# A change to a kernel

A Trainium2 kernel in raw Bass. Each change is traced through the code before it is run; then its result is given, and at the end why.

## The inputs

From the reference program:

~~~python
D_MODEL = 1024
BATCH = 1
SEQ = 512
DEPTH = 1
CHUNK = 64
N_LEFT_CHUNKS = 8
BAND = (N_LEFT_CHUNKS + 1) * CHUNK
A_HEADS = 8
A_HEAD_DIM = 64
A_WIDTH = A_HEADS * A_HEAD_DIM
REL_CLIP = 256
B_HEADS = 8
B_HEAD_DIM = 64
B_WIDTH = B_HEADS * B_HEAD_DIM
IDX_HEADS = 8
IDX_DIM = 32
TOPK_MAX = 256
Q_BLOCK = 128
ROPE_THETA = 500000.0
ROT_DIM_B = B_HEAD_DIM // 4
ROT_DIM_IDX = IDX_DIM // 4
EPS = 1e-6
NEG = -1e30
SPLIT_SIZES = (
    A_WIDTH, A_WIDTH, A_WIDTH, A_WIDTH,
    B_WIDTH, B_HEAD_DIM, B_HEAD_DIM, B_WIDTH,
    IDX_HEADS * IDX_DIM, IDX_DIM, IDX_HEADS,
    D_MODEL, D_MODEL,
)
IN_WIDTH = sum(SPLIT_SIZES)
DEPTH_2 = 2
N_MIXERS = 2
N_A_LAYERS = (DEPTH_2 + 1) // 2
N_B_LAYERS = DEPTH_2 // 2
HG_HEADS = 6
HG_KDIM = 128
HG_VDIM = 128
HG_CHUNK = 64
HG_F = HG_HEADS * HG_KDIM
HG_V = HG_HEADS * HG_VDIM
MLA_HEADS = 6
MLA_Q_LORA = 384
MLA_KV_LORA = 256
MLA_NOPE = 128
MLA_ROPE = 64
MLA_QK = MLA_NOPE + MLA_ROPE
MLA_VDIM = 128
ROPE_THETA_2 = 10000.0
MIX_W = 768
def setup_inputs(seed=0):
    out = dict(first_inputs(seed))
    for name, value in second_inputs(seed + 1).items():
        if name != "x":
            out[name + "_2"] = value
    return out
def setup_inputs(seed=0):
    import zlib
    import numpy as np
    out = dict(_drawn_inputs(seed))
    spreads = {}
    factors = {'norm_gain': 3.452,
     'b_merge': 8.0,
     'rel_bias': 5.569,
     'mix_norm_g_2': 3.402,
     'ffn_norm_g_2': 2.84,
     'mem_norm_g_2': 8.0,
     'mem_q_norm_g_2': 8.0,
     'mem_k_norm_g_2': 8.0,
     'conv_b_2': 2.913,
     'hg_lb_logits_2': 2.902,
     'hg_out_norm_g_2': 4.622,
     'mla_qa_norm_g_2': 8.0,
     'mla_kva_norm_g_2': 8.0,
     'mla_q_norm_g_2': 8.0,
     'mla_k_norm_g_2': 8.0}
    for name, (base, spread) in spreads.items():
        noise = np.random.default_rng([zlib.crc32(name.encode()), seed]).standard_normal(out[name].shape)
        drawn = base * np.exp(spread * noise) if base else spread * noise
        out[name] = __import__('jax').numpy.asarray(drawn.astype(out[name].dtype))
    for name, factor in factors.items():
        out[name] = (out[name] * factor).astype(out[name].dtype)
    return out
~~~

## The kernel

This version passes the check below. Parts that the changes do not touch are left out, as marked.

~~~python
import itertools
from contextlib import ExitStack
import numpy as np
import concourse.bass as bass
from concourse import mybir
F32 = mybir.dt.float32
F32R = mybir.dt.float32r
I32 = mybir.dt.int32
I8 = mybir.dt.int8
ALU = mybir.AluOpType
ACT = mybir.ActivationFunctionType
P = 128
TOK = 512
# ... lines 14 to 22 left out
DH = 64
NHEAD = 8
IDXH = 8
IDXD = 32
# ... lines 27 to 46 left out
        self.slabs, self.banks, self.kts, self.empties = slabs, banks, kts, empties
# ... lines 48 to 50 left out
def plan_stream():
    jobs, emptied, place, before, n, u, at_ = {}, [], [], [], 0, 0, 0
    count = {"act": 0, "dve": 0}
    latest = {}
    def add(name, nslab, nbank, kts, who, among=(0, 1, 2, 3)):
# ... lines 56 to 58 left out
        for _ in range(nbank):
# ... lines 60 to 62 left out
            at_ = at_ % len(among) + 1
# ... lines 64 to 77 left out
    at_ = 0
    for k in range(KD):
        add(f"za{k}", 1, 1, KD, "act", (2, 4))
    at_ = 0
# ... lines 82 to 99 left out
    at_ = 0
# ... lines 101 to 104 left out
    at_ = 0
# ... lines 106 to 129 left out
    at_ = 0
    add("uv1", 1, NT, 2, "act", (4, 3, 0, 1))
    at_ = 0
    ffn(1)
    return jobs, emptied, place, before, n
JOBS, EMPTIED, PLACE, BEFORE, NSLAB = plan_stream()
NSLAB = -(-(NSLAB + SPLIT) // RING) * RING
# ... lines 137 to 160 left out
SCALED = [f"{g}{k}" for g in ("ga", "gb", "za", "zb") for k in range(KD if g[0] == "z" else 4)]
# ... lines 162 to 173 left out
def build(nc, stream, xt_in, memt_in, pars, convp, consts, rope_tabs, toep, masks8, resets, cz_in, pos_in, out):
    with ExitStack() as ctx:
        BASE = 16512
        KB = 1024
        def at(name, shape, kb, dt=F32):
            return nc.alloc_sbuf_tensor_at(name, shape, dt, offset=BASE + int(kb * KB))
        def bank(name):
            return ctx.enter_context(nc.psum_tensor(name, [P, TOK], F32))
        def sem(name):
            return ctx.enter_context(nc.semaphore(name))
        X = at("X", [P, KD, TOK], 0)
        XH = at("XH", [P, KD, TOK], 16, F32R)
        XL = at("XL", [P, KD, TOK], 32, F32R)
# ... lines 187 to 194 stand in the diff
        CW = at("CW", [P, 2, FF, 8], 88)
        SB = at("SB", [P, 2, TOK], 90)
        PB = at("PB", [P, 3, TOK], 94)
        PT = at("PT", [P, 2, TOK], 100)
        SQ = at("SQ", [P, 2, TOK], 104)
        RS = at("RS", [P, TOK], 108)
        TMP = at("TMP", [P, 2, TOK], 110)
# ... lines 202 to 206 left out
        A0 = 115
# ... lines 208 to 210 left out
        QB = at("QB", [P, 4, TOK], A0 + 24)
# ... lines 212 to 214 left out
        IQ = at("IQ", [P, 2, TOK], A0 + 48)
        IK = at("IK", [P, TOK], A0 + 52)
        COSI = at("COSI", [P, TOK], A0 + 54)
        SINI = at("SINI", [P, TOK], A0 + 56)
        KBT = at("KBT", [P, TOK], A0 + 58)
        COSB = at("COSB", [P, TOK], A0 + 60)
        SINB = at("SINB", [P, TOK], A0 + 62)
        VB = at("VB", [P, NT, DH], A0 + 64)
# ... lines 223 to 228 stand in the diff
        YBH = at("YBH", [P, 4, TOK], A0 + 24, F32R)
        MH = at("MH", [P, KD, TOK], A0 + 32, F32R)
# ... lines 231 to 241 left out
        HB = at("HB", [P, HG, TOK], A0 + 0)
# ... lines 243 to 247 left out
        MSK = at("MSK", [P, 7 * DH + P], A0 + 72, I8)
        MSKI = at("MSKI", [P, 7 * DH + P], A0 + 76, I32)
# ... lines 250 to 260 left out
        QR = at("QR", [P, 3, TOK], A0 + 32)
# ... lines 262 to 266 left out
        ANG = at("ANG", [P, 3, TOK], A0 + 0)
# ... lines 268 to 273 left out
        COSM = at("COSM", [P, TOK], A0 + 80)
        SINM = at("SINM", [P, TOK], A0 + 82)
        POSI = at("POSI", [P, TOK], A0 + 84, I32)
        KPR = at("KPR", [P, TOK], A0 + 60)
        YLM = at("YLM", [P, 2, TOK], A0 + 68, F32R)
        HALF = [slice(0, DH), slice(DH, P)]
# ... lines 280 to 282 left out
        DBS = ctx.enter_context(nc.psum_tensor("DB", [P, 4, TOK], F32))
        SC = [bank(f"SC{i}") for i in range(2)]
# ... lines 285 to 291 stand in the diff
        SUMS_AT = {"mk": (SC[0], 0), "qm0": (SC[0], 16), "hoa": (TB, 16), "hob": (TB, 32), "hoc": (TB, 40),
                   "qm1": (OB, 12), "qn": (SC[0], 28), "kn": (SC[0], 52)}
# ... lines 294 to 314 left out
        act_emptied = sem("act_emptied")
# ... lines 316 to 349 left out
        vb_turned = sem("vb_turned")
# ... lines 351 to 355 left out
        sum_made = sem("sum_made")
        x_back = sem("x_back")
# ... lines 358 to 363 stand in the diff
        iacc_done = sem("iacc_done")
        qk_done = sem("qk_done")
# ... lines 366 to 482 left out
        for name, it in (("ab", list(steps_a()) + list(steps_b())), ("m0", list(steps_m(0))),
# ... lines 484 to 493 left out
            for s in it:
                if name == "lm":
                    s["left"] = {3: 12, 5: 15}.get(s["grp"], 0) if s["kind"] == "l" else 13 * s["grp"]
# ... lines 497 to 502 left out
        def _(sp):
# ... lines 504 to 508 left out
            sp.dma_start(CONST[:, :, :], consts).then_inc(consts_in, 16)
            for j in range(2, RING):
                sp.dma_start(RAW[:, j, :], stream[j]).then_inc(raw_in[j], 16)
            for i, t in enumerate((COSI, SINI, COSB, SINB)):
# ... lines 513 to 520 left out
            for m in range(KD):
                sp.wait_ge(dve_emptied, EMPTIED[JOBS[f"dn1{m}"].banks[0]][1])
# ... lines 523 to 525 left out
        def _(pool):
# ... lines 527 to 531 left out
            def lows(first, end):
# ... lines 533 to 535 left out
                with pool.Fori(a, b) as it:
                    for j in range(RING):
# ... lines 538 to 543 stand in the diff
            pool.wait_ge(decays_ready, 1)
            pool.wait_ge(exp_done, segments["m0"][-1][1]["g"] + 1)
# ... lines 546 to 568 left out
            for half, made, done in ((slice(0, SLAB // 2), hi_half, lo_half), (slice(SLAB // 2, SLAB), hi_done, lo_done)):
                pool.wait_ge(made, 1 if made is hi_half else n + 1)
                nc.gpsimd.tensor_tensor(WL[:, n % SPLIT, half], RAW[:, n % RING, half],
                                        WH[:, n % SPLIT, half].bitcast(F32), ALU.subtract).then_inc(done, 1)
# ... lines 573 to 575 left out
        def _(pe):
            mm = nc.tensor.matmul
            def wait_empty(u):
                if BEFORE[u] is not None:
                    who, c = EMPTIED[BEFORE[u]]
                    pe.wait_ge(act_emptied if who == "act" else dve_emptied, c)
# ... lines 582 to 584 left out
            def feature_tiles(name, hi, lo, n=TOK, xready=None, inputs=None):
                job = JOBS[name]
                u = job.banks[0]
# ... lines 588 to 609 left out
            def packed_tiles(name, operands):
# ... lines 611 to 614 left out
                for a, (hi, lo) in enumerate(operands):
                    wait_empty(job.banks[a])
# ... lines 617 to 629 left out
            def token_tiles(name, hi, lo, n, tiles=NT, xready=None):
                job = JOBS[name]
                per = job.kts // len(job.slabs)
                for j, sl in enumerate(job.slabs):
                    pe.wait_ge(lo_done, sl + 1)
                    s = sl % SPLIT
                    for kk in range(per):
# ... lines 637 to 639 left out
                        for t in range(tiles):
                            if k == 0:
                                wait_empty(job.banks[t])
# ... lines 643 to 665 left out
            def norm_sum(q, n=TOK):
                pe.wait_ge(acc_done, ACC[q] + (KD - 1 if q in SQB else 1))
                if q == 3:
                    sum_cols(SC[0][:, 4:8], TMP[:, 1, 0:n], ONES[:, 0:1]).then_inc(ss_done, 1)
                else:
                    sum_cols(SC[0], PB[:, 0 if q in SQB else 2, 0:n], ONES[:, 0:1]).then_inc(ss_done, 1)
            def norm_spread(q, n=TOK):
                pe.wait_ge(rs_ready, rooted(q) + 1)
                if q == 3:
                    spread(OB, TMP[:, 0, 0:n]).then_inc(rs_spread, 1)
                else:
                    spread(SC[1], RS[:, 0:n]).then_inc(rs_spread, 1)
            def attention(seg, banks_read, beside=None, pieces=lambda k: 2 * (k >= 2), third=(), turned=()):
# ... lines 679 to 681 left out
                for k in range(n + 3):
                    if k < n:
# ... lines 684 to 690 left out
                        for a in range(len(pair[0]["qk"])):
                            for s in pair:
                                if s["kind"] == "m1" and s is pair[1]:
                                    pe.wait_ge(qk_done, s["g"])
                                last = mm(s["score"][:, 0:s["w"]], *s["qk"][a], start=(a == 0), stop=(a == len(s["qk"]) - 1))
                                if a == len(s["qk"]) - 1:
                                    last.then_inc(qk_done, 1)
                    for _ in range(pieces(k) if beside is not None else 0):
                        next(beside, None)
                    if k >= 3:
# ... lines 701 to 706 left out
                        for t in range(nv):
                            for e, s in enumerate(pair):
                                last = mm(s["o"], s["v"][t], pt[:, e, P * t:P * t + P], start=(t == 0), stop=(t == nv - 1))
                        last.then_inc(pv_done, 1)
                    if 2 <= k < n + 2:
# ... lines 712 to 715 left out
                        for wait in turned if k == 2 else ():
                            pe.wait_ge(*wait)
                        for e, s in enumerate(pair):
                            pe.wait_ge(nrm_done, s["g"] + 1)
                            for t in range(s["w"] // P):
                                last = nc.tensor.transpose(tb[:, e, P * t:P * t + P], PROB[s["g"] % 4][:, P * t:P * t + P], IDENT)
# ... lines 722 to 730 stand in the diff
                q0, names, m, nt = GROUPS[group]
                bank_, c0 = SUMS_AT[group]
                idxs = HEADS[names[a]][1]
                c = c0 + m * nt * a
                o, idx = bank_[:, c:c + m * nt], idxs[part]
                mat = BONES[:, 0:P:DH] if m == 2 else ONES[:, 0:1]
                sq = (TMP[:, int(names[a][2]) % 2, :] if group[:2] == "ho" else square_at(idx))[:, 0:P * nt]
                pe.wait_ge(hs_sq, idx + 1)
                if group == "qn":
                    o = bank_[:, c0 + 8 * (a // 2) + (a % 2) * (part == 0):c0 + 8 * (a // 2) + 8]
                    mat = BONES[:, 0:P:DH] if part else mat
                    sum_cols(o, sq, mat, part == 1 and a == 0, part == 0 and a == MLH - 1, 2).then_inc(hs_ss, 1)
                else:
                    sum_cols(o, sq, mat, part == 0, part == len(idxs) - 1).then_inc(hs_ss, 1)
            def head_spread(name, bank_=None):
# ... lines 746 to 751 left out
                src = HB[:, int(name[2]), :] if group[:2] == "ho" else RH[q % 2]
                if group == "mk":
                    c = slice(MEM * (q % 2), MEM * (q % 2) + MEM)
                    bank_, src = (SC[1], OB)[q // 2][:, c], RH[q // 2][:, c]
                spread(bank_ if bank_ is not None else (SC[1], OB)[q % 2], src[:, 0:n]).then_inc(hs_rb, 1)
            pe.wait_ge(zeros_set, 1)
            for _ in range(5):
                mm(OB[:, :], PT[:, 0, 0:P], PT[:, 0, :], start=True, stop=True)
            feature_job("vbiw", xh, xl, xready=0)
            feature_job("iq0", xh, xl)
            pe.wait_ge(consts_in, 16)
            norm_sum(0)
            pe.wait_ge(*emptied("vbiw"))
            for t in range(NT):
                last = nc.tensor.transpose(TB[:, 128 * t:128 * t + 72], SQ[0:72, 1, P * t:P * t + P], IDENT[0:72, 0:72])
            last.then_inc(vb_turned, 1)
# ... lines 768 to 783 stand in the diff
                    if n:
                        pe.wait_ge(irelu_done, n)
                    for h in range(4):
                        r = slice(IDXD * h, IDXD * h + IDXD)
                        mm(LOGIT[h][:, 0:P * (i + 1)], IQ[r, four, P * i:P * i + P], IK[r, 0:P * (i + 1)],
                           start=True, stop=True).then_inc(ilog_done, 1)
                        n += 1
                    feature_job(fill[n // 4 - 1], xh, xl)
            token_job("va", xh, xl, 512)
# ... lines 793 to 801 stand in the diff
            gates = itertools.chain(*(feature_tiles(k, xh, xl) for k in [f"za{k}" for k in range(KD)] + ["zb0"]))
            attention(segments["ab"], [], gates, lambda k: 2 if k < 32 else 1, turned=[emptied("gb3"), (roped, 8)])
# ... lines 804 to 835 left out
            feature_job("qm00", xh, xl, inputs=lambda j: emptied(f"o1_{j}", dve_emptied))
# ... lines 837 to 895 left out
            def output_spread(a):
                pe.wait_ge(*((ho_out, 4), (ho_out, 5), emptied("hg4", dve_emptied), (lv_cp, 59), (lv_cp, 60), (ho_out, 6))[a])
# ... lines 898 to 903 left out
            for h in range(HG):
                tiles = GATE_AT.get(h, [1, 2, 3, 4, 5, 7, 7, 8])
                for l in range(10):
                    if l:
                        level(h, l)
                    if h and l == 6:
                        if h == 1:
                            pe.wait_ge(*emptied("hg0", dve_emptied))
# ... lines 912 to 997 left out
            sum_cols(OB[:, 4:8], SQ[:, 0, :], ONES[:, 0:1]).then_inc(lat_ss, 1)
            feature_job("cq0", xh, xl)
            pe.wait_ge(kpe_sq, 1)
            sum_cols(SC[0][:, 76:80], PB[:, 2, :], BONES[:, 0:1]).then_inc(kpe_ss, 1)
# ... lines 1002 to 1011 left out
            pe.wait_ge(*emptied("ckv1", dve_emptied))
            packed_job("ukn0", [ckv] * 4)
            pe.wait_ge(lat_acc, 2)
            sum_cols(OB[:, 8:12], PB[:, 0, :], ONES[:, 0:1]).then_inc(lat_ss, 1)
# ... lines 1016 to 1021 left out
            pe.wait_ge(*emptied("cq2", dve_emptied))
# ... lines 1023 to 1053 left out
            pe.wait_ge(roped, 12)
# ... lines 1055 to 1067 left out
        def _(act):
# ... lines 1069 to 1082 left out
            def evac(name, dst, func=ACT.Copy, t=0, width=TOK, **kw):
                job_ready(name)
                A(dst, DB[JOBS[name].bank(t)][:, 0:width], func, **kw).then_inc(act_emptied, 1)
            def norm_squares(ni, src, ready, n=TOK, tiles=range(KD)):
                for k in tiles:
# ... lines 1088 to 1090 left out
                    A(SQ[:, k % 2, 0:n] if k else PB[:, 0, 0:n], src(k), ACT.Square).then_inc(sq_done, 1)
# ... lines 1092 to 1109 left out
            def head_square(idx, src, n=TOK):
# ... lines 1111 to 1116 left out
                A(square_at(idx)[:, 0:n], src, ACT.Square).then_inc(hs_sq, 1)
# ... lines 1118 to 1126 left out
            def attention(seg, after=None, ending=None, outputs=False):
# ... lines 1128 to 1133 left out
                for k in range(n + 1):
                    if k == n and ending is not None:
                        ending()
                    if k < n:
                        for s in seg[k]:
# ... lines 1139 to 1142 left out
                            A(PROB[g % 4][:, 0:s["w"]], SHIFT[g % 4][:, 0:s["w"]], ACT.Exp, scale=s.get("rq", -1.0),
                              bias=ST[:, g % 4:g % 4 + 1], accum_out=ST[:, 8 + g % 4:9 + g % 4]).then_inc(exp_done, 1)
                            if after is not None:
# ... lines 1146 to 1152 left out
                        A(pt, tb, ACT.Copy).then_inc(pt_done, 1)
                    if outputs and k >= 2:
# ... lines 1155 to 1160 stand in the diff
            act.wait_ge(one_set, 1)
            A(ST[:, 30:31], ST[:, 31:32], ACT.Sqrt)
# ... lines 1163 to 1173 left out
            A(SQ[0:72, 1, :], DB[JOBS["vbiw"].bank()][0:72, :], ACT.Copy).then_inc(act_emptied, 1)
            norm_std(0)
            evac("iq0", IQ[:, 0, :])
            act.wait_ge(lb_e, 1)
            A(LBC[:, 0:18], LBC[:, 0:18], ACT.Exp).then_inc(lb_e, 1)
            act.wait_ge(vb_turned, 1)
            turned = TB[:, :].rearrange("p (t n) -> p t n", n=P)
            act.wait_ge(col_ready, 1)
            for t in range(NT):
                A(IW[:, t, :], turned[:, t, DH:DH + IDXH], ACT.Identity, scale=ST[:, 20 + t:21 + t])
# ... lines 1184 to 1191 stand in the diff
            for i in range(1, NT):
                w = P * (i + 1)
# ... lines 1194 to 1203 left out
            act.wait_ge(roped, 4)
            for p in range(2):
                act.dma_start(TP[:, p, :, :], toep[p]).then_inc(toep_in[p], 16)
            for t in range(NT):
# ... lines 1208 to 1213 stand in the diff
                evac(name, *args, **kw)
            for k in range(4):
                scaled_evac(f"ga{k}", GA[:, k, :], ACT.Silu)
            for k in range(4):
                scaled_evac(f"gb{k}", GB[:, k, :], ACT.Silu)
            def next_bias(s):
                done, at_ = divmod(s["g"] // 2 - 5, 4)
                if s is segments["ab"][s["g"] // 2][0] and at_ == 0 and done >= 0:
# ... lines 1222 to 1226 left out
            act.wait_ge(act_emptied, EMPTIED[JOBS["za7"].banks[0]][1])
# ... lines 1228 to 1254 left out
            def memory_values(l):
                job_ready(f"mv{l}")
                for t in range(2):
                    A(MVT[l][:, t, :], DB[JOBS[f"mv{l}"].bank(t)][:, 0:MEM], ACT.Identity, scale=ST[:, 28 + t:29 + t]
                      ).then_inc(act_emptied, 1)
            def memory_squares(l):
                for k in range(2):
                    act.wait_ge(dve_emptied, EMPTIED[JOBS[f"mk{l}{k}"].banks[0]][1])
# ... lines 1263 to 1276 left out
            act.wait_ge(act_emptied, EMPTIED[JOBS["qm01"].banks[0]][1])
            for k in range(2):
                head_square(HEADS[f"qm0{k}"][1][0], QM[:, k, :])
            for k in range(HG):
# ... lines 1281 to 1287 left out
                A(HK[:, k, :], b[:, :], ACT.Sigmoid, scale=-1.0).then_inc(act_emptied, 1)
            for k in range(HG):
                act.wait_ge(act_emptied, EMPTIED[JOBS[f"hf{k}"].banks[0]][1])
                A(HB[:, k, :], HB[:, k, :], ACT.Ln, scale=LBC[:, 30 + k:31 + k], bias=LBC[:, 24 + k:25 + k]).then_inc(hf_ln, 1)
            for k in range(HG):
                split_past(f"hq{k}")
                act.wait_ge(rscaled, HG + k + 1)
                A(HQ[:, k, :], DB[JOBS[f"hq{k}"].bank()], ACT.Silu).then_inc(act_emptied, 1)
# ... lines 1296 to 1299 left out
            def values(k, tiles=range(NT)):
                for t in tiles:
                    A(HV[:, t, 384 * k:384 * k + 384], DB[JOBS[f"hv{k}"].bank(t)][:, 0:384], ACT.Identity,
                      scale=ST[:, 24 + t:25 + t]).then_inc(act_emptied, 1)
# ... lines 1304 to 1322 left out
            act.wait_ge(act_emptied, EMPTIED[JOBS["hv1"].banks[1]][1])
# ... lines 1324 to 1326 left out
            def head_out(h):
                act.wait_ge(ho_mm, h + 1)
                A(HQ[:, h, :], OB[:, :], ACT.Copy).then_inc(ho_out, 1)
# ... lines 1330 to 1332 left out
            def square(use, src):
                if use >= 2:
                    act.wait_ge(hs_ss, HEADS[f"ho{use - 2}"][1][0] + 1)
                A(TMP[:, use % 2, :], src, ACT.Square).then_inc(hs_sq, 1)
# ... lines 1337 to 1376 left out
            def high_in_halves(name):
# ... lines 1378 to 1381 left out
                for half, made in ((slice(0, SLAB // 2), hi_half), (slice(SLAB // 2, SLAB), hi_done)):
                    A(WH[:, n % SPLIT, half], RAW[:, n % RING, half], ACT.Copy).then_inc(made, 1)
                split_next[0] = n + 1
            high_in_halves("wo02")
            def tail(l, ni):
# ... lines 1387 to 1392 left out
                with act.Fori(0, FF // 2) as it:
                    for jj in range(2):
# ... lines 1395 to 1403 left out
                        act.wait_ge(dve_emptied, it * 4 + (EMPTIED[u0 + 2 * jj][1]))
# ... lines 1405 to 1420 left out
            def evacuated(name, t=0):
                act.wait_ge(act_emptied, EMPTIED[JOBS[name].banks[t]][1])
# ... lines 1423 to 1459 left out
            for k in range(3):
# ... lines 1461 to 1463 left out
                A(QR[:, k, :], b[:, :], ACT.Identity, scale=col("qn", 1)).then_inc(act_emptied, 1)
# ... lines 1465 to 1481 left out
            def head_values(k):
                act.wait_ge(slab_used, JOBS[f"uv{k}"].done)
                for t in range(NT):
                    A(MV[:, t, 384 * k:384 * k + 384], DB[JOBS[f"uv{k}"].bank(t)][:, 0:384], ACT.Identity,
                      scale=VSCALE[:, t:t + 1]).then_inc(act_emptied, 1)
# ... lines 1487 to 1491 left out
            def last_values(s):
                if s is segments["lm"][0][1]:
                    head_values(1)
                if s is segments["lm"][2][1]:
# ... lines 1496 to 1499 left out
        def _(dve):
            V = nc.vector
            chain = [0]
            def link(ins):
                chain[0] += 1
                ins.then_inc(dve_chain, 1)
                dve.wait_ge(dve_chain, chain[0])
# ... lines 1507 to 1522 left out
            def first_out(name, dst, scale=1.0):
                dve.wait_ge(slab_used, JOBS[name].done)
                V.scalar_tensor_tensor(dst, DB[JOBS[name].bank()], scale, ROOT0[:, :], ALU.mult, ALU.mult).then_inc(dve_emptied, 1)
            def split_out(hi, lo, src, signal=None):
                link(V.tensor_copy(hi, src))
                last = V.tensor_tensor(lo, src, hi.bitcast(F32), ALU.subtract)
                if signal is None:
# ... lines 1530 to 1540 stand in the diff
                dve.wait_ge(x_back, k + 1)
                V.scalar_tensor_tensor(flat(XL[:, dk, :]), DB[b], gain, flat(XH[:, dk, :]).bitcast(F32), ALU.mult, ALU.subtract
                                       ).then_inc(dve_emptied, 1)
# ... lines 1544 to 1553 left out
            def head_copy(group, a, dst):
# ... lines 1555 to 1557 left out
                V.tensor_copy(dst[:, 0:P * nt].rearrange("p (t n) -> p t n", n=P // m),
                              HR[:, g % 2, c, :].broadcast_to([P, w, P // m])).then_inc(hs_bc, 1)
            def head_root(name, n=TOK):
                q = spread_of(name)
                dve.wait_ge(hs_rb, q - q % 2 + 2 if name[:2] == "mk" else q + 1)
                if name[:2] == "mk":
                    return (SC[1], OB)[q // 2][:, MEM * (q % 2):MEM * (q % 2) + MEM]
                return (SC[1], OB)[q % 2][:, 0:n]
            def group_out(s):
                dve.wait_ge(pv_done, s["g"] // 2 + 1)
                p, src = s["grp"], s["bank"][:, :]
                if s["kind"] in "ab":
                    gate, hi, lo = (GA, YAH, YAL) if s["kind"] == "a" else (GB, YBH, YBL)
                    t = p
                    link(V.tensor_tensor(TMP[:, 0, :], src, gate[:, p, :], ALU.mult))
                    src = TMP[:, 0, :]
# ... lines 1574 to 1576 left out
                else:
                    t = p + 6 * (s["kind"] == "m1")
                    dve.wait_ge(o_high, LATENT_OUT[t] - 10)
                    V.tensor_tensor(YL1[:, t, :], src, YH1[:, t, :].bitcast(F32), ALU.subtract).then_inc(o_out, 1)
                    return
                link(V.tensor_copy(hi[:, t, :], src))
                yield
                low = YLM[:, p, :] if s["kind"] == "m0" else lo[:, t, :]
                V.tensor_tensor(low, src, hi[:, t, :].bitcast(F32), ALU.subtract).then_inc(o_out, 1)
                if src is not s["bank"]:
                    dve.wait_ge(o_out, s["group"] + 1)
            def attention(seg, beside=None, keep=False, between=None):
# ... lines 1589 to 1598 left out
                for k in range(n + 4):
                    for _ in range(4 if beside is not None and k >= 2 else 0):
# ... lines 1601 to 1619 left out
                    if between is not None and k <= n:
# ... lines 1621 to 1632 left out
                        pass
                dve.wait_ge(tr_done, seg[-1][0]["g"] // 2 + 1)
# ... lines 1635 to 1640 stand in the diff
                dve.wait_ge(xh_done, k + 1)
                V.scalar_tensor_tensor(XL[:, k, :], X[:, k, :], col("norm_gain", k), XH[:, k, :].bitcast(F32), ALU.mult,
# ... lines 1643 to 1656 left out
            V.tensor_scalar(ST[:, 20:24], NR[:, :, 0], float(IDXH ** -0.5 * IDXD ** -0.5), None, ALU.mult).then_inc(col_ready, 1)
# ... lines 1658 to 1667 left out
            link(V.tensor_tensor(GAIN2, PAR[:, c1:c1 + KD], PAR[:, c2:c2 + KD], ALU.mult))
            V.tensor_scalar(mx, om, float(P ** -0.5), None, ALU.mult).then_inc(lb_done, 1)
# ... lines 1670 to 1680 stand in the diff
                w = P * (i + 1)
                sc = MB[:, off:off + w]
                for h in range(IDXH):
# ... lines 1684 to 1691 left out
                    if n in (4, 8):
                        first_out(f"qa{n // 4 + 1}", QA[:, n // 4 + 1, :], DH ** -0.5)
# ... lines 1694 to 1710 left out
            for _ in range(40):
                next(chosen)
# ... lines 1713 to 1719 stand in the diff
                if k and k % 4 == 0:
                    first_scaled(f"za{k // 4 - 1}")
            attention(segments["ab"], between=gates_scaled)
            dve.wait_ge(o_out, 8)
            for k in range(KD):
# ... lines 1725 to 1728 left out
                V.tensor_tensor(TMP[:, 0, :], DB[j.bank()][:, :], ZA[:, k, :], ALU.mult).then_inc(dve_emptied, 1)
                dve.wait_ge(act_emptied, EMPTIED[JOBS[f"zb{k}"].banks[0]][1])
                V.tensor_tensor(TMP[:, 1, :], DB[j.bank(1)][:, :], SQ[:, k % 2, :], ALU.mult).then_inc(dve_emptied, 1)
                dve.wait_ge(dve_emptied, EMPTIED[j.banks[1]][1])
                link(V.tensor_tensor(TMP[:, 0, :], TMP[:, 0, :], TMP[:, 1, :], ALU.add))
                split_out(MH[:, k, :], ML[:, k, :], TMP[:, 0, :], zb_used)
# ... lines 1735 to 1737 left out
            link(V.memset(TB[:, :], 0.0))
            link(V.memset(OB[:, :], 0.0))
            for k in range(KD):
# ... lines 1741 to 1749 left out
                late_low(LATE[2] + k, k, j.bank(), GAIN2[:, k:k + 1], ((TB, SQ), (OB, PB)))
# ... lines 1751 to 1760 left out
            V.tensor_copy(PB[:, 2, :], TB[:, :]).then_inc(acc_done, 1)
            V.tensor_copy(TMP[:, 1, :], OB[:, :]).then_inc(acc_done, 1)
# ... lines 1763 to 1776 left out
            for src, dst in ((24, RS), (20, TMP[:, 0, :])):
                V.tensor_copy(dst[:, 0:TOK].rearrange("p (t n) -> p t n", n=P),
                              ST[:, src:src + 4].rearrange("p (t o) -> p t o", o=1).broadcast_to([P, NT, P])).then_inc(rs_ready, 1)
# ... lines 1780 to 1838 left out
            def output_made(h, bank_):
                dve.wait_ge(hs_rb, spread_of(f"ho{h}") + 1)
                link(V.scalar_tensor_tensor(bank_, HQ[:, h, :], LBC[:, 0:1], bank_, ALU.mult, ALU.mult))
                dve.wait_ge(dve_emptied, EMPTIED[JOBS[f"hg{h}"].banks[0]][1])
                V.tensor_tensor(bank_, bank_, HGT[:, h, :], ALU.mult).then_inc(out_made, 1)
            def output_gated(h):
                dve.wait_ge(hs_sq, HEADS[f"ho{h}"][1][0] + 1)
                dve.wait_ge(dve_emptied, EMPTIED[JOBS[f"hg{h}"].banks[0]][1])
# ... lines 1847 to 1872 left out
            def place(h, l):
# ... lines 1874 to 1882 left out
                if l < 7:
                    m = LEVELS[l]
                    V.copy_predicated(PT[:, h % 2, :].rearrange("p (t n s m) -> p t n s m", t=NT, s=2, m=m)[:, :, :, 1, :],
                                      MSK[:, DH * l:DH * l + DH].rearrange("p (t n m) -> p t n m", t=1, m=m
                                                                           ).broadcast_to([P, NT, DH // m, m]),
                                      s[:, 0:DH * NT].rearrange("p (t n m) -> p t n m", t=NT, m=m)).then_inc(lv_cp, 1)
# ... lines 1889 to 1945 left out
            def tail(l, ni, gain):
# ... lines 1947 to 1961 left out
                with dve.Fori(0, FF // 2) as it:
                    for jj in range(2):
# ... lines 1964 to 1978 left out
                        V.tensor_tensor(TMP[:, jj, :], PT[:, jj, :], PB[:, jj, :], ALU.mult).then_inc(cv_g, 1)
# ... lines 1980 to 1982 left out
                        V.tensor_copy(gh, TMP[:, jj, :]).then_inc(dve_chain, 1)
                        dve.wait_ge(dve_chain, it * 6 + (c0 + 3 * jj + 3))
                        V.tensor_tensor(gl, TMP[:, jj, :], gh.bitcast(F32), ALU.subtract).then_inc(g_done, 1)
# ... lines 1986 to 2006 left out
            def angle(i):
                dst, quarter = ANG[:, 2 * i, :], 0.25 * i
                link(V.tensor_scalar(turns, ang, float(1 / (2 * np.pi)), quarter, ALU.mult, ALU.add))
                link(V.tensor_scalar(turns, turns, ROUND, ROUND, ALU.add, ALU.subtract))
                link(V.scalar_tensor_tensor(dst, turns, -TURN[0], ang, ALU.mult, ALU.add))
                link(V.scalar_tensor_tensor(dst, turns, -TURN[1], dst, ALU.mult, ALU.add))
                link(V.scalar_tensor_tensor(dst, turns, -TURN[2], dst, ALU.mult, ALU.add))
                link(V.tensor_scalar(dst, dst, float(2 * np.pi * quarter), HALFTURN, ALU.add, ALU.min))
                V.tensor_scalar(dst, dst, -HALFTURN, None, ALU.max).then_inc(ang_done, 1)
# ... lines 2016 to 2018 left out
            link(V.tensor_scalar(EPSM, VAR, DH * EPS, None, ALU.mult))
            link(V.reciprocal(IVAR, VAR))
            latent_low("ckv0", CKL[:, 0, :], CKH[:, 0, :], col("kva", 0), 1)
            turns, ang = ANG[:, 1, :], PT[:, 1, :]
            dve.wait_ge(pos_ready, 16)
            link(V.tensor_copy(PT[:, 0, :], POSI[:, :]))
            link(V.tensor_scalar(ang, PT[:, 0, :], col("inv"), None, ALU.mult))
# ... lines 2026 to 2030 left out
            V.tensor_scalar(KPR[:, :], DB[JOBS["kpe"].bank()], col("kn", 1), None, ALU.mult).then_inc(dve_emptied, 1)
            dve.wait_ge(lat_ss, 1)
            link(V.scalar_tensor_tensor(VKV2[:, 0:4], OB[:, 4:8], 1.0 / 256, EPSV, ALU.mult, ALU.add))
# ... lines 2034 to 2048 left out
            link(V.scalar_tensor_tensor(EPSQ, OB[:, 8:12], 1.0 / 384, EPSV, ALU.mult, ALU.add))
            link(V.tensor_scalar(EPSQ, EPSQ, 192 * EPS, None, ALU.mult))
            dve.wait_ge(kv_spread, 1)
            dve.wait_ge(dve_emptied, EMPTIED[JOBS["kpe"].banks[0]][1])
# ... lines 2053 to 2059 stand in the diff
            V.tensor_tensor(kn.rearrange("p (h t) -> p h t", t=NT), SC[0][:, c:c + 24].rearrange("p (h t) -> p h t", t=NT),
                            KS[:, :, :].broadcast_to([P, MLH, NT]), ALU.add).then_inc(kn_sum, 1)
# ... lines 2062 to 2076 stand in the diff
            qn, c = HR[:, GROUPS["qn"][0] % 2, 0:24, 0], SUMS_AT["qn"][1]
            V.tensor_tensor(qn.rearrange("p (k t e) -> p k t e", k=3, e=2),
# ... lines 2079 to 2086 left out
def host_layout(inputs):
# ... lines 2088 to 2091 left out
    qa, ka, va, ga, qb, kb, vb, gb, iq, ik, iw, za, zb = (w_in[:, o[i]:o[i + 1]] for i in range(13))
    stream = np.zeros((NSLAB, P, SLAB), np.float32)
    def tiles(w):
        return w.reshape(-1, P, w.shape[1]).transpose(1, 0, 2)
    def feature(name, w):
        t = tiles(w)
        for a, n in enumerate(JOBS[name].slabs):
            part = t[:, 8 * a:8 * a + 8, :]
            stream[n, :, :part.shape[1] * P] = part.reshape(P, -1)
# ... lines 2101 to 2103 left out
    def token(name, w):
        t, slabs = tiles(w), JOBS[name].slabs
        per = t.shape[1] // len(slabs)
        for a, n in enumerate(slabs):
            part = t[:, per * a:per * a + per, :]
            stream[n, :, :per * w.shape[1]] = part.reshape(P, -1)
    def c(w, k):
        return w[:, P * k:P * k + P]
    feature("vbiw", np.concatenate([vb, iw, np.zeros((D, P - DH - IDXH), np.float32)], 1))
    feature("iq0", c(iq, 0))
    feature("iq1", c(iq, 1))
    feature("ik", np.concatenate([ik] * 4, 1))
    feature("kb", np.concatenate([kb] * 2, 1))
    for name, w in (("qa", qa), ("ka", ka), ("qb", qb), ("ga", ga), ("gb", gb)):
# ... lines 2118 to 2162 left out
    inv_m = (np.float32(10000.0) ** (-np.arange(32, dtype=np.float32) / np.float32(32))).astype(np.float32)
    pars = np.zeros((P, NCOL), np.float32)
    qn, kn = f["mla_q_norm_g_2"][0], f["mla_k_norm_g_2"][0]
    for name, v in (("norm_gain", cols(f["norm_gain"][0])), ("final_gain", cols(f["final_norm_gain"])),
# ... lines 2167 to 2177 left out
                    ("eps", np.tile(np.array([EPS, DH * EPS, 192 * EPS], np.float32), (P, 1)))):
        pars[:, COLS[name][0]:COLS[name][0] + COLS[name][1]] = v
    convp = np.zeros((P, 2, FF, 8), np.float32)
    for l in range(2):
        for half in range(2):
            for tap in range(3):
                convp[:, l, :, 4 * half + tap] = cols(f["conv_w_2"][l, tap, 2816 * half:2816 * half + 2816])
            convp[:, l, :, 4 * half + 3] = cols(f["conv_b_2"][l, 2816 * half:2816 * half + 2816])
    def rotation(head, rot):
        m, half = np.zeros((P, P), np.float32), rot // 2
        for b in range(0, P, head):
            for j in range(half):
                m[b + half + j, b + j] = -1.0
                m[b + j, b + half + j] = 1.0
        return m
# ... lines 2193 to 2200 stand in the diff
        ang = (np.arange(TOK, dtype=np.float32)[None, :] * inv[:, None]).astype(np.float64)
        c_, s_ = np.ones((P, TOK), np.float32), np.zeros((P, TOK), np.float32)
# ... lines 2203 to 2209 stand in the diff
    at_ = 256 + np.minimum(part - c_ + TOK - P, 256)
    toep = f["rel_bias"][0][:, at_].reshape(4, 2, P, TOK).transpose(0, 2, 1, 3).copy()
    toep[:, :CHUNK, :, TOK - CHUNK:] = NEG
    s_, t_ = part, free
    levels = [((s_ // (2 * m) == t_ // (2 * m)) & (s_ // m % 2 == 0))[:, np.arange(P) // m % 2 == 1] for m in LEVELS]
    masks8 = np.concatenate(levels + [s_ == t_], 1).astype(np.int32)
    resets = np.tile((np.arange(TOK) % P != 0).astype(np.float32), (P, 1))
    cz = np.where(c_ - (TOK - P) <= part, np.float32(0), np.float32(NEG)).astype(np.float32)
    xt = np.ascontiguousarray(f["x"][0].T).reshape(KD, P, TOK)
    memt = np.ascontiguousarray(f["mem_2"][0].T.reshape(KD, P, MEM).transpose(1, 0, 2))
    return dict(stream=stream, xt=xt, memt=memt, pars=pars, convp=convp, consts=consts, rope=rope_tabs,
                toep=toep, masks8=masks8, resets=resets, cz=cz, pos=f["positions_2"][0].astype(np.int32))
# ... lines 2222 to 2235 left out
~~~

## The check

Each version is built for the chip and then run in the instruction-level simulator with its race detector on. The run must end, and the outputs must be finite and agree with the reference within bounds. A version can fail by a data race, a semaphore race, a deadlock, NaN or inf, wrong values, a read of memory that it has not written, or a refusal by the build. The simulator fills memory that was never written with NaN and refuses most reads of bytes that still belong to an earlier tile. The race detector takes semaphore waits and drains, with what follows from them, as order. Queue order serves between TensorE's matmuls and transposes, except in the row-tile case below; on another engine it does not order a compute instruction's write after an earlier compute instruction's read, whatever the distance. It also counts as data races, when nothing orders them, two engines on one PSUM bank and 32-partition quadrant, reads included; two matmuls from different row tiles of one tiling mode into one bank and quadrant; and two Pool instructions in which different Q7 cores both read or both write the same 16 partitions, the cores being counted from each operand's start partition. A wait on an engine's compute instruction covers its earlier compute instructions. Most reads of SBUF or PSUM bytes last written under another tensor's name are refused, padding included.

## Change 1, to the kernel above

~~~diff
--- before.py
+++ after.py
@@ -187,8 +187,8 @@
         RAW = at("RAW", [P, RING, SLAB], 48)
         WH = at("WH", [P, SPLIT, SLAB], 64, F32R)
         WL = at("WL", [P, SPLIT, SLAB], 72, F32R)
-        CONST = at("CONST", [P, 7, P], 80)
-        IDENT, ONES, BONES, ROTB, ROTI, ROTM, CHB = (CONST[:, i, :] for i in range(7))
+        CONST = at("CONST", [P, 5, P], 80)
+        IDENT, ONES, BONES, ROTM, CHB = (CONST[:, i, :] for i in range(5))
         CZ = at("CZ", [P, TOK], 84)
         PAR = at("PAR", [P, NCOL], 86)
         LBC = at("LBC", [P, 6 * HG], 87)
@@ -223,6 +223,8 @@
         IW = at("IW", [P, NT, IDXH], A0 + 65)
         MB = at("MB", [P, 1152], A0 + 66)
         ZA = at("ZA", [P, KD, TOK], A0 + 71)
+        TURNED = at("TURNED", [P, 8, TOK], A0 + 71)
+        IQT, IKT, KBTT, QBT = TURNED[:, 0:2, :], TURNED[:, 2, :], TURNED[:, 3, :], TURNED[:, 4:8, :]
         YAH = at("YAH", [P, 4, TOK], A0 + 0, F32R)
         YAL = at("YAL", [P, 4, TOK], A0 + 8, F32R)
         YBL = at("YBL", [P, 4, TOK], A0 + 16, F32R)
@@ -285,7 +287,6 @@
         TB = bank("TB")
         OB = bank("OB")
         DB = [DBS[:, i, :] for i in range(4)] + [TB[:, :]]
-        RB = [TB, OB]
         RH = [RS, SB[:, 1, :]]
         LOGIT = (SC[0], SC[1], TB, OB)
         RELU = (SB[:, 0, :], SB[:, 1, :], PB[:, 0, :], PB[:, 1, :])
@@ -358,6 +359,11 @@
         squared = sem("squared")
         scaled = sem("scaled")
         rot_done = sem("rot_done")
+        turn_clear = sem("turn_clear")
+        iq_turned = sem("iq_turned")
+        ik_turned = sem("ik_turned")
+        kb_turned = sem("kb_turned")
+        qb_turned = sem("qb_turned")
         roped = sem("roped")
         ilog_done = sem("ilog_done")
         irelu_done = sem("irelu_done")
@@ -538,6 +544,7 @@
                         low(j, it * RING + j)
                 for n in range(b * RING, end):
                     low(n % RING, n)
+            nc.gpsimd.memset(TURNED[:, 4:8, :], 0.0).then_inc(turn_clear, 1)
             s0 = JOBS["hg0"].slabs[0]
             lows(0, JOBS["za7"].done + SPLIT)
             lows(JOBS["za7"].done + SPLIT, s0 + 1)
@@ -722,9 +729,8 @@
                         last.then_inc(tr_done, 1)
             def rotate(r, mat, src, ready):
                 pe.wait_ge(*ready)
-                if r >= 2:
-                    pe.wait_ge(roped, r - 1 if r < 8 else r)
-                mm(RB[r % 2 if r < 8 else 0][:, :], mat, src, start=True, stop=True).then_inc(rot_done, 1)
+                pe.wait_ge(roped, r)
+                mm(TB[:, :], mat, src, start=True, stop=True).then_inc(rot_done, 1)
             def emptied(name, by=act_emptied):
                 return by, EMPTIED[JOBS[name].banks[-1]][1]
             def head_sum(group, a, part=0):
@@ -768,16 +774,12 @@
             feature_job("iq1", xh, xl)
             norm_spread(0)
             feature_job("ik", xh, xl)
-            pe.wait_ge(vb_turned, 2)
-            rotate(0, ROTI, IQ[:, 0, :], emptied("iq0"))
-            rotate(1, ROTI, IQ[:, 1, :], emptied("iq1"))
             feature_job("kb", xh, xl)
             feature_job("qa0", xh, xl)
-            rotate(2, ROTI, IK[:, :], emptied("ik"))
-            rotate(3, ROTB, KBT[:, :], emptied("kb"))
             feature_job("qa1", xh, xl)
             n = 0
             fill = ["qa2", "qa3", "ka0", "ka1", "ka2", "ka3"]
+            pe.wait_ge(vb_turned, 2)
             pe.wait_ge(roped, 4)
             for i in range(1, NT):
                 for four in range(IDXH // 4):
@@ -793,9 +795,6 @@
             for g in ("qb", "ga", "gb"):
                 for k in range(4):
                     feature_job(f"{g}{k}", xh, xl)
-                    turned = {("ga", 2): 0, ("ga", 3): 1, ("gb", 0): 2, ("gb", 1): 3}.get((g, k))
-                    if turned is not None:
-                        rotate(4 + turned, ROTB, QB[:, turned, :], emptied(f"qb{turned}"))
             pe.wait_ge(irelu_done, n)
             pe.wait_ge(*emptied("ka3", dve_emptied))
             pe.wait_ge(*emptied("va"))
@@ -1155,6 +1154,12 @@
                         high_out(seg[k - 2])
                 if outputs:
                     high_out(seg[n - 1])
+            def turn_halves(dst, src, head, half, name, signal):
+                act.wait_ge(turn_clear, 2)
+                act.wait_ge(act_emptied, EMPTIED[JOBS[name].banks[0]][1])
+                for h in range(P // head):
+                    for to, at_ in ((head * h, head * h + half), (head * h + half, head * h)):
+                        act.dma_start(dst[to:to + half], src[at_:at_ + half]).then_inc(signal, 16)
             act.dma_start(PAR[:, :], pars).then_inc(pars_in, 16)
             for k in range(1, KD, 2):
                 act.dma_start(X[:, k, :], xt_in[k]).then_inc(x_in[k], 16)
@@ -1184,8 +1189,11 @@
                 last = A(VB[:, t, :], turned[:, t, 0:DH], ACT.Identity, scale=NR[:, t, :])
             last.then_inc(vb_turned, 1)
             evac("iq1", IQ[:, 1, :])
+            turn_halves(IQT, IQ, IDXD, 4, "iq1", iq_turned)
             evac("ik", IK[:, :])
+            turn_halves(IKT, IK, IDXD, 4, "ik", ik_turned)
             evac("kb", KBT[:, :])
+            turn_halves(KBTT, KBT, DH, 8, "kb", kb_turned)
             split_past("qa0")
             split_past("qa1")
             n = 0
@@ -1208,6 +1216,7 @@
                 evac("va", VA[:, t, :], ACT.Identity, t=t, scale=NR[:, t, :])
             for k in range(4):
                 evac(f"qb{k}", QB[:, k, :], scale=DH ** -0.5)
+            turn_halves(QBT, QB, DH, 8, "qb3", qb_turned)
             def scaled_evac(name, *args, **kw):
                 split_past(name)
                 act.wait_ge(xscaled, SCALED.index(name) + 1)
@@ -1530,11 +1539,11 @@
                     link(last)
                 else:
                     last.then_inc(signal, 1)
-            def rope(r, x, cos, sin):
-                dve.wait_ge(rot_done, r + 1)
+            def rope(r, x, cos, sin, turned, ready):
+                dve.wait_ge(*ready)
                 if r:
                     dve.wait_ge(roped, r)
-                link(V.tensor_tensor(TMP[:, 0, :], RB[r % 2 if r < 8 else 0][:, :], sin, ALU.mult))
+                link(V.tensor_tensor(TMP[:, 0, :], turned, sin, ALU.mult))
                 link(V.tensor_tensor(x, x, cos, ALU.mult))
                 V.tensor_tensor(x, x, TMP[:, 0, :], ALU.add).then_inc(roped, 1)
             def late_low(k, dk, b, gain, sums=((SC[1], SQ),)):
@@ -1635,6 +1644,7 @@
                 return itertools.chain(*leaving)
             V.memset(ST[:, 31:32], 1.0).then_inc(one_set, 1)
             V.memset(PT[:, 0, :], 0.0).then_inc(zeros_set, 1)
+            V.memset(TURNED[:, 0:4, :], 0.0).then_inc(turn_clear, 1)
             dve.wait_ge(pars_in, 16)
             for k in range(KD):
                 dve.wait_ge(x_in[k], 16)
@@ -1670,11 +1680,11 @@
             dve.wait_ge(tabs_in, 16 * 6)
             for table in (COSI, SINI, COSB, SINB):
                 link(V.tensor_tensor(table[:, :], table[:, :], ROOT0[:, :], ALU.mult))
-            rope(0, IQ[:, 0, :], COSI[:, :], SINI[:, :])
-            rope(1, IQ[:, 1, :], COSI[:, :], SINI[:, :])
+            for k in range(2):
+                rope(k, IQ[:, k, :], COSI[:, :], SINI[:, :], IQT[:, k, :], (iq_turned, 16 * 8))
             first_out("qa0", QA[:, 0, :], DH ** -0.5)
-            rope(2, IK[:, :], COSI[:, :], SINI[:, :])
-            rope(3, KBT[:, :], COSB[:, :], SINB[:, :])
+            rope(2, IK[:, :], COSI[:, :], SINI[:, :], IKT[:, :], (ik_turned, 16 * 8))
+            rope(3, KBT[:, :], COSB[:, :], SINB[:, :], KBTT[:, :], (kb_turned, 16 * 4))
             first_out("qa1", QA[:, 1, :], DH ** -0.5)
             n, off = 0, 0
             for i in range(1, NT):
@@ -1713,7 +1723,7 @@
             for k in range(8):
                 first_scaled(SCALED[k])
                 if 2 <= k < 6:
-                    rope(2 + k, QB[:, k - 2, :], COSB[:, :], SINB[:, :])
+                    rope(2 + k, QB[:, k - 2, :], COSB[:, :], SINB[:, :], QBT[:, k - 2, :], (qb_turned, 16 * 4))
                 for _ in range(3 if k < 2 else KD if k == 6 else 0):
                     next(chosen, None)
             def gates_scaled(k):
@@ -2053,7 +2063,7 @@
             V.tensor_tensor(KPR[:, :], KPR[:, :], SC[1][:, :], ALU.mult).then_inc(gain_done, 1)
             dve.wait_ge(sin_done, 2)
             dve.wait_ge(gain_done, 1)
-            rope(8, KPR[:, :], COSM[:, :], SINM[:, :])
+            rope(8, KPR[:, :], COSM[:, :], SINM[:, :], TB[:, :], (rot_done, 1))
             dve.wait_ge(roped, 9)
             dve.wait_ge(hs_ss, HEADS["kn5"][1][0] + 1)
             kn, c = HR[:, GROUPS["kn"][0] % 2, 0:24, 0], SUMS_AT["kn"][1]
@@ -2062,15 +2072,15 @@
             query_sums("qm1")
             dve.wait_ge(kn_std, 1)
             V.reciprocal(kn, kn).then_inc(kn_root, 1)
-            rope(9, QR[:, 0, :], COSM[:, :], SINM[:, :])
+            rope(9, QR[:, 0, :], COSM[:, :], SINM[:, :], TB[:, :], (rot_done, 2))
             def keys(*heads):
                 for h in heads:
                     r, half = head_root(f"kn{h}"), HALF[h % 2]
                     link(V.scalar_tensor_tensor(KN[:, h, :], KN[:, h, :], GAINQK, r, ALU.mult, ALU.mult))
                     V.tensor_tensor(KR[half, h // 2, :], KPR[half, :], r[half], ALU.mult).then_inc(hs_done, 1)
-            rope(10, QR[:, 1, :], COSM[:, :], SINM[:, :])
+            rope(10, QR[:, 1, :], COSM[:, :], SINM[:, :], TB[:, :], (rot_done, 3))
             keys(0, 1)
-            rope(11, QR[:, 2, :], COSM[:, :], SINM[:, :])
+            rope(11, QR[:, 2, :], COSM[:, :], SINM[:, :], TB[:, :], (rot_done, 4))
             keys(2, 3, 4, 5)
             query_roots("qm1")
             dve.wait_ge(hs_ss, max(HEADS[f"qn{h}"][1][0] for h in range(MLH)) + 1)
@@ -2193,8 +2203,7 @@
     part, free = np.arange(P)[:, None], np.arange(P)[None, :]
     chb = np.where((part < CHUNK) & (free >= CHUNK), np.float32(NEG), np.float32(0))
     consts = np.stack([np.eye(P, dtype=np.float32), np.ones((P, P), np.float32),
-                       (part // DH == free // DH).astype(np.float32), rotation(DH, 16), rotation(IDXD, 8),
-                       rotation(DH, 64), chb], 1).astype(np.float32)
+                       (part // DH == free // DH).astype(np.float32), rotation(DH, 64), chb], 1).astype(np.float32)
     def rope_table(head, rot):
         half = rot // 2
         inv = (np.float32(500000.0) ** (-np.arange(half, dtype=np.float32) / np.float32(half))).astype(np.float32)
@@ -2203,7 +2212,7 @@
         for b in range(0, P, head):
             for a in range(2):
                 c_[b + half * a:b + half * a + half] = np.cos(ang)
-                s_[b + half * a:b + half * a + half] = np.sin(ang)
+                s_[b + half * a:b + half * a + half] = np.sin(ang) if a else -np.sin(ang)
         return c_, s_
     rope_tabs = np.stack([*rope_table(IDXD, 8), *rope_table(DH, 16)])
     c_ = np.arange(TOK)[None, :]
~~~

### Trace

1. The hunks in order.
- CONST shrinks from 7 to 5 planes, and ROTB and ROTI go.
- TURNED [P, 8, TOK] is added at A0+71 (same offset as ZA), with views IQT (planes 0-1), IKT (2), KBTT (3) and QBT (4-7).
- RB is removed.
- Five semaphores are added: turn_clear, iq_turned, ik_turned, kb_turned, qb_turned.
- Pool memsets planes 4-7.
- rotate always uses TB and always waits `roped, r`.
- Eight early rotates leave PE, and `vb_turned, 2` moves to just before the logit loop.
- ACT gains turn_halves (SBUF to SBUF DMAs), called after iq1, ik, kb and qb3.
- rope takes its turned operand and its wait as arguments.
- DVE memsets planes 0-3.
- The rope calls are rewritten; calls 8 to 11 wait for rot_done 1 to 4.
- On the host, consts loses two planes and sine is negated for the first half.

2. CONST. Names in order are IDENT, ONES, BONES, ROTM, CHB. The host stacks eye, ones, block ones, rotation(DH, 64), chb on axis 1, which gives [128, 5, 128] in the same order. The tile ends at 82.5 KiB, below CZ at 84. The DRAM declaration is in left-out lines.

3. Does the arithmetic stay the same? The old matrix has `m[b + half + j, b + j] = -1` and `m[b + j, b + half + j] = 1`. A matmul gives lhsT.T @ rhs, so out[b+j] = -src[b+half+j] and out[b+half+j] = src[b+j]. The new copy moves `src[at_:at_+half]` to `dst[to:to+half]` with (to, at_) = (32h, 32h+4) and (32h+4, 32h), so halves are swapped without a sign. The host now has -sin for a = 0 and +sin for a = 1, and the products agree. Head 64 with half 8 matches rope_table(DH, 16), and head 32 with half 4 matches rope_table(IDXD, 8). Rows outside the rotary part have sin 0. Ropes 8 to 11 use ROTM with SINM, which is not one of the four host tables, so its sign must not change, and it does not.

4. Are the rows no DMA writes initialised? With head 32 the DMAs fill partitions 0-7, 32-39, 64-71 and 96-103. The others hold memset zeros under the name TURNED, since all views are slices of it. Zero times sin 0 is finite. DVE writes planes 0-3 and Pool 4-7, and each adds 1 to turn_clear. ACT waits for 2, the sum of all increments, so both must have finished. No other subset meets that wait.

5. DMA source order. `act.wait_ge(act_emptied, EMPTIED[JOBS[name].banks[0]][1])` waits for the evacuation's own increment, so a DMA issued from ACT cannot read before the ACT write lands. For "iq1" the wait covers iq0, an earlier ACT instruction, and "qb3" covers qb0 to qb2. IQ and QB go whole, as [4, 2, 512] and [8, 4, 512]; dim 0 carries the partitions on both sides, and later dims stay in the row. The dtype is F32 on both sides, so there is no cast.

6. DMA completion counts. IQ: 128//32 = 4 heads times 2 makes 8 DMAs, 128 = 16*8. IK: the same, 128. KBT: 2 heads times 2 makes 4 DMAs, 64 = 16*4. QB: four DMAs each carrying all four planes, 64. The Trainium skill's DMA page warns that several DMAs on one semaphore cannot be told apart at partial counts. Here every wait is for the complete total, so all have landed. A 4-partition DMA uses few engines, but the same page says the sequencer makes up the remaining increments to 16.

7. The write `V.tensor_tensor(x, x, cos, ALU.mult)` overwrites the DMA's source. rope first does `dve.wait_ge(*ready)` for the full total, so the source reads are complete. rope(0) and rope(1) both wait for 128, covering both planes. ACT's evacuation is ordered through the DMA. The tail still waits `roped, r` before TMP[:, 0, :] is rewritten, which closes write-after-read on the queue.

8. TURNED against ZA. Bytes run from A0+71 for 16 KiB to A0+87, the same extent as ZA. Does a ZA write overtake a read of QBT? ZA's evacuations follow `xscaled` for za, per SCALED and scaled_evac. DVE calls `first_scaled(f"za...")` in gates_scaled, used by the attention after the loop `for k in range(8)`. Ropes 4 to 7 occur at k = 2 to 5. Thus a wait on xscaled of at least 9 covers those ropes. The za evacuation line itself is left out, but za appears in SCALED. ZA is then written under its own name before group reads of `ZA[:, k, :]`, and TURNED is not read afterwards.

9. Neighbours of TURNED. MB is 1152*4 = 4608 bytes from A0+66, ending at A0+70.5. MSK, MSKI, COSM, SINM, POSI and YLM's end (A0+72) overlap ZA's extent, so they belong after ZA's use. An early tensor that died before ZA could be among the left-out declarations; none printed is one. The region's upper end does not grow.

10. PSUM after the removed rotates. TB holds the transposed vb and iw until ACT reads them and raises vb_turned to 2. Between the old and new place of that wait PE issues kb, qa0 and qa1 only, which use the default banks 0-3 of DB, not TB. The logit loop writes LOGIT = SC0, SC1, TB, OB after `vb_turned, 2` and `roped, 4`. ROOT0, which the ropes' tables use, is made by then. OB before it saw only warm-up matmuls. Nothing is uncovered.

11. Later TB and OB. Ropes 4 to 7 used to read TB and OB from DVE; now they read SBUF, so conflicts there only diminish. PE waits `irelu_done, n` before the attention, and `turned=[emptied("gb3"), (roped, 8)]` still holds the k = 2 step for QB. No printed score reads QB before that wait.

12. Could the new chain deadlock? DVE's rope(0) needs iq_turned, from ACT after evac iq1. ACT before it needs vb_turned and col_ready, and DVE signals col_ready before the ropes. ACT's waits after iq1 are for ik and kb, which PE computes with no rope needed. PE's `roped, 4` needs ropes 0 to 3, with qa0 emptied between; qa0's matmuls precede that wait. The Pool memset stands before the lows calls, so its increment needs no slab; what precedes it in lines 527-531 is not printed. ropes 4 to 7 need only qb3's evacuation, ahead of the scaled evacuations on ACT, so `xscaled` forms no cycle.

13. rot_done is now raised four times, by rotates 8 to 11. Rotate 8 waits roped 8, rope 8 waits rot_done 1, rotate 9 waits roped 9, and so on to rot_done 4. The rotate calls lie in left-out lines. Their indices agree with `roped, 12`, and for r >= 8 both old and new code use TB with wait r.

14. Operand rules. rope's first multiply has two SBUF inputs starting in quadrant 0, so the VectorE hang condition on different quadrants does not arise. Pool's memset is in SBUF at partition 0 with 128 rows. `IQ[at_:at_+half]` indexes only dim 0; `r[half]` and `stream[j]` show the same partial form.

15. Weighing. No fault was met on a printed line. The riskiest new access is ACT's ZA write over QBT, closed by scaled_evac's wait on xscaled behind ropes 4 to 7. Next is the in-place rope over a DMA source, closed by the full-count `dve.wait_ge(*ready)`. What remains is an unseen early tensor in A0+71 to A0+87. The forecast is a pass.

Verdict before the run: it passes the check (chance of passing: 82 in 100).

### Result

The version passed the check. It also gave the right result on a Trainium2 chip.

## Why change 1 passed

A near version read memory that it had not written, or went out of bounds:

~~~text
RuntimeError: Attempt to read data for sbuf tensor IQT_89 (id: 46) accessed memory that's potentially conflicting with
  - TURNED_93 (line 179, 
~~~

From that version to this one:

~~~diff
--- before.py
+++ after.py
@@ -224,9 +224,6 @@
         MB = at("MB", [P, 1152], A0 + 66)
         ZA = at("ZA", [P, KD, TOK], A0 + 71)
-        IQT = at("IQT", [P, 2, TOK], A0 + 71)
-        IKT = at("IKT", [P, TOK], A0 + 75)
-        KBTT = at("KBTT", [P, TOK], A0 + 77)
-        QBT = at("QBT", [P, 4, TOK], A0 + 79)
         TURNED = at("TURNED", [P, 8, TOK], A0 + 71)
+        IQT, IKT, KBTT, QBT = TURNED[:, 0:2, :], TURNED[:, 2, :], TURNED[:, 3, :], TURNED[:, 4:8, :]
         YAH = at("YAH", [P, 4, TOK], A0 + 0, F32R)
         YAL = at("YAL", [P, 4, TOK], A0 + 8, F32R)
~~~

The change could most easily have broken on the rows of `TURNED` that no DMA fills. With head 32 the copies land on 8 partitions out of every 32; with head 64 on 16 out of every 64. `rope` then reads all 128 partitions, so the other rows must hold finite data, written under the name that is read.

DVE's `V.memset(TURNED[:, 0:4, :], 0.0)` and Pool's memset of planes 4 to 7 write them. ACT's `act.wait_ge(turn_clear, 2)` needs both increments before any copy starts. The line `IQT, IKT, KBTT, QBT = TURNED[:, 0:2, :], ...` makes the four operands slices of that one tensor.

In the near version `IQT`, `IKT`, `KBTT` and `QBT` were separate tensors at the same offsets. The memsets wrote the same bytes, but as `TURNED`. The message names the pair: a read of `IQT_89` conflicting with `TURNED_93`. The rule is stated by the check: most reads of bytes last written under another tensor's name are refused. The rows left to the memset are likely the ones refused; the message gives no rows.

The order and the bytes are the same under either set of names, so that refusal concerns tensor names. The near version on a chip: not run. The present version gave the right result on one.

The trace in hindsight. The forecast was right. Step 4 decided it: "under the name TURNED, since all views are slices of it", with both increments needed to reach 2. Recounted: 128//32 = 4 heads times 2 is 8 copies, 128; 128//64 = 2 times 2 is 4 copies, 64; `MB` is 4608 bytes. Steps 8, 9, 12 and 13 rested partly on left-out lines: the ZA evacuation, other tensors in that range, Pool's earlier instructions, the later rotate calls. The pass settles those doubts for the simulator, and the chip's right result agrees.

To carry over. When a full-height read replaces a matmul result with partly copied SBUF rows, check that the remaining rows are initialised, before the copies if the same write covers the copied rows too, and through the same tensor that the reader names; most reads of bytes last written through an alias at the same offset are refused by this check.
